# A change to a kernel

A Trainium2 kernel in raw Bass. Each change is traced through the code before it is run; then its result is given, and at the end why.

## The inputs

From the reference program:

~~~python
D_MODEL = 1024
BATCH = 1
SEQ = 256
DEPTH = 2
GRID_W = 64
N_MIXERS = 2
NORM_EPS = 1e-6
ROPE_THETA = 10000.0
RET_HEADS = 4
RET_DK = 256
RET_DV = 512
RET_QK = RET_HEADS * RET_DK
RET_V = RET_HEADS * RET_DV
RET_CHUNK = 128
ATT_HEADS = 8
ATT_KV_HEADS = 2
ATT_HD = 128
ATT_GROUP = ATT_HEADS // ATT_KV_HEADS
ATT_Q = ATT_HEADS * ATT_HD
ATT_KV = ATT_KV_HEADS * ATT_HD
Q_BLOCK = 128
D_FF = 2816
N_EXPERTS = 8
TOP_K = 2
D_FF_EXPERT = 3584
kernel_name = 'hybrid_retention_gqa_moe_adaln_encoder'
_drawn_inputs = setup_inputs
def setup_inputs(seed: int = 0) -> dict:
    key = jax.random.key(seed)
    ks = iter(jax.random.split(key, 40))
    D = D_MODEL
    def nrm(shape, scale):
        return jax.random.normal(next(ks), shape, jnp.float32) * scale
    def gain(n):
        return 1.0 + nrm((n,), 0.02)
    a = 5.0 + jnp.arange(RET_HEADS, dtype=jnp.float32)
    base_logit = jnp.log(2.0 ** a - 1.0)
    inp = {}
    inp['x'] = nrm((BATCH, SEQ, D), 1.0)
    inp['c'] = nrm((BATCH, D), 1.0)
    inp['l0_ada_w'] = nrm((D, 6 * D), 0.5 * D ** -0.5)
    inp['l0_ada_b'] = nrm((6 * D,), 0.01)
    inp['l0_norm1_g'] = gain(D)
    inp['l0_norm2_g'] = gain(D)
    inp['l0_ret_w_in'] = nrm((D, 2 * RET_QK + 2 * RET_V), D ** -0.5)
    inp['l0_ret_decay_logit'] = base_logit[None, :] + nrm((2, RET_HEADS), 0.01)
    inp['l0_ret_gn_g'] = gain(RET_V)
    inp['l0_ret_w_out'] = nrm((RET_V, D), RET_V ** -0.5)
    inp['l0_ffn_w_gate'] = nrm((D, D_FF), D ** -0.5)
    inp['l0_ffn_w_up'] = nrm((D, D_FF), D ** -0.5)
    inp['l0_ffn_w_down'] = nrm((D_FF, D), D_FF ** -0.5)
    inp['l1_ada_w'] = nrm((D, 6 * D), 0.5 * D ** -0.5)
    inp['l1_ada_b'] = nrm((6 * D,), 0.01)
    inp['l1_norm1_g'] = gain(D)
    inp['l1_norm2_g'] = gain(D)
    inp['l1_attn_w_qkv'] = nrm((D, ATT_Q + 2 * ATT_KV), D ** -0.5)
    inp['l1_attn_q_norm_g'] = gain(ATT_HD)
    inp['l1_attn_k_norm_g'] = gain(ATT_HD)
    inp['l1_attn_w_out'] = nrm((ATT_Q, D), ATT_Q ** -0.5)
    inp['l1_moe_w_router'] = nrm((D, N_EXPERTS), D ** -0.5)
    inp['l1_moe_b_router'] = nrm((N_EXPERTS,), 0.01)
    inp['l1_moe_w_gate'] = nrm((N_EXPERTS, D, D_FF_EXPERT), D ** -0.5)
    inp['l1_moe_w_up'] = nrm((N_EXPERTS, D, D_FF_EXPERT), D ** -0.5)
    inp['l1_moe_w_down'] = nrm((N_EXPERTS, D_FF_EXPERT, D), D_FF_EXPERT ** -0.5)
    inp['final_ada_w'] = nrm((D, 2 * D), 0.5 * D ** -0.5)
    inp['final_ada_b'] = nrm((2 * D,), 0.01)
    inp['final_norm_g'] = gain(D)
    return inp
def setup_inputs(seed=0):
    import zlib
    import numpy as np
    out = dict(_drawn_inputs(seed))
    spreads = {}
    factors = {'l0_ada_b': 3.97,
     'l0_norm1_g': 5.802,
     'l0_norm2_g': 5.995,
     'l0_ret_gn_g': 6.686,
     'l1_ada_b': 4.733,
     'l1_norm1_g': 8.0,
     'l1_norm2_g': 18.632,
     'l1_attn_q_norm_g': 8.0,
     'l1_attn_k_norm_g': 8.0,
     'l1_moe_b_router': 29.209,
     'final_ada_b': 4.39,
     'final_norm_g': 7.756}
    for name, (base, spread) in spreads.items():
        noise = np.random.default_rng([zlib.crc32(name.encode()), seed]).standard_normal(out[name].shape)
        drawn = base * np.exp(spread * noise) if base else spread * noise
        out[name] = jnp.asarray(drawn.astype(out[name].dtype))
    for name, factor in factors.items():
        out[name] = (out[name] * factor).astype(out[name].dtype)
    return out
~~~

## The kernel

This version passes the check below. Parts that the changes do not touch are left out, as marked.

~~~python
from contextlib import ExitStack
import numpy as np
import concourse.bass as bass
from concourse import mybir
P = 128
D = 1024
SEQ = 256
TT = SEQ // P
KT = D // P
GRID_W = 64
RH, RDK, RDV = 4, 256, 512
RQK, RV = RH * RDK, RH * RDV
# ... lines 13 to 85 left out
                c[:, cc + o:cc + o + n] = np.cos(ang[t * P:(t + 1) * P])
                c[:, cs + o:cs + o + n] = np.sin(ang[t * P:(t + 1) * P])
    c[:, C_EPS] = EPS
    c[:, C_EPS + 1:C_EPS + 1 + TT] = np.arange(SEQ).reshape(TT, P).T
    c[:, C_EPS + 3:C_EPS + 3 + TT] = np.arange(SEQ).reshape(TT, P).T - NOWHERE
    j = np.arange(P)[:, None]
    i = np.arange(SEQ)[None]
    dist = np.zeros((P, 2, TT, SEQ), np.float32)
    for jt in range(TT):
        d = i - (j + jt * P)
        dist[:, 0, jt] = np.maximum(d, 0)
        dist[:, 1, jt] = np.maximum(-d, 0)
    return c, dist.reshape(P, -1)
def encoder(nc, x, l0_ada_w, l0_ada_b, l0_norm2_g, l0_ret_w_in, l0_ret_decay_logit,
            l0_ret_gn_g, l0_ret_w_out, l0_ffn_w_gate, l0_ffn_w_up, l0_ffn_w_down, l1_ada_w, l1_ada_b,
            l1_norm1_g, l1_norm2_g, l1_attn_w_qkv, l1_attn_q_norm_g, l1_attn_k_norm_g, l1_attn_w_out,
            l1_moe_w_router, l1_moe_b_router, l1_moe_w_gate, l1_moe_w_up, l1_moe_w_down,
            final_ada_w, final_ada_b, final_norm_g, consts, dist, columns, out):
    ctx = ExitStack()
    with ctx:
        base = (nc.sbuf_base + 31) // 32 * 32 + 64
        top = [0]
        def at(name, shape, offset, dt=F32):
            return nc.alloc_sbuf_tensor_at(name, [P] + shape, dt, offset=base + 4 * offset)
        def sb(name, shape, dt=F32):
            o = top[0]
            n = int(np.prod(shape))
            top[0] = o + (n + 7) // 8 * 8
            return at(name, shape, o, dt)
        def sem(name):
            return ctx.enter_context(nc.semaphore(name))
        stage = sb("stage", [RING, UW])
        lo = at("lo", [RING, UW], 0, F32R)
        hi = sb("hi", [HRING, UW], F32R)
        ada_at = top[0]
        ada_w = sb("ada_w", [2, AK, AC])
        xT0 = at("xT0", [AK, SEQ], ada_at)
        ada_b = sb("ada_b", [AC])
        acc_at = top[0]
        ada_acc = sb("ada_acc", [2, AC])
        ada_lo = at("ada_lo", [2, AC], acc_at, F32R)
        m_at = top[0]
        mods_at = top[0]
        mods = sb("mods", [2, 3, D])
        vecs = at("vecs", [4, KT], mods_at)
        pm = at("pm", [4, KT], mods_at + 4 * KT)
        xr = at("xr", [TT, D], mods_at + 3 * D)
        xs = sb("xs", [TT, D])
        h_at = top[0]
        hs = sb("hs", [TT, D])
        gn = at("gn", [RV], h_at)
        g_at = top[0]
        normg = sb("normg", [D])
        ropet = at("ropet", [3, 256], g_at)
        xT1 = at("xT1", [AK, SEQ], g_at)
        rqk = [None] * RH
        cst = sb("cst", [C_N])
        cact = sb("cact", [KT])
        nstat = sb("nstat", [3, TT])
        ssq, root, rstd = (nstat[:, i, :] for i in range(3))
        warm = sb("warm", [8])
        declog = sb("declog", [2 * RH])
        decexp = sb("decexp", [2 * RH])
        decln = sb("decln", [2 * RH])
        gstat = sb("gstat", [8, 6])
        gmv = sb("gmv", [8, 2])
        groot = sb("groot", [8])
        grstd = sb("grstd", [8])
        comb = sb("comb", [TT, E])
        meta = sb("meta", [2 * N_TAB + 8], I32)
        R = top[0]
        KW = 256
        assert (base + 4 * R) % 128 == 64
        hT_hi = at("hT_hi", [KT, SEQ], R, F32R)
        hT_lo = at("hT_lo", [KT, SEQ], R + 8 * KW, F32R)
        squares1 = at("squares1", [TT, D], R)
        squares = at("squares", [TT, D], R + 28 * KW)
        pre_w = [at(f"pre_w{i}", [KT, 2, HALF], R + 32 * i * KW) for i in range(2)]
        proj = at("proj", [N_IN, TT, CB], R + 16 * KW)
        dst = at("dst", [2, TT * SEQ], R + 60 * KW)
        dec = at("dec", [RH, TT * SEQ], mods_at)
        rqk[0] = at("rqk0", [2, 2, SEQ], g_at)
        rqk[1] = at("rqk1", [2, 2, SEQ], R + 8 * KW)
        rqk[2] = at("rqk2", [2, 2, SEQ], R + 12 * KW)
        rqk[3] = rqk[1]
        yT_hi = at("yT_hi", [2 * KT, SEQ], R + 16 * KW, F32R)
        yT_lo = at("yT_lo", [2 * KT, SEQ], R + 32 * KW, F32R)
        yT = at("yT", [AK, SEQ], R + 28 * KW)
        finrow = at("finrow", [AC], R + 62 * KW)
        hi_f = at("hi_f", [UW], R + 48 * KW, F32R)
        fin_hi = at("fin_hi", [AC], R + 58 * KW, F32R)
        ones_r = at("ones_r", [P], R + 60 * KW, F32R)
        ada_hi = at("ada_hi", [2, AC], R + 48 * KW, F32R)
        halfsq = at("halfsq", [CB], R + 56 * KW)
        fsil = at("fsil", [TT, FCH], R + 16 * KW)
        fact = at("fact", [TT, FCH], R + 18 * KW)
        faT_hi = at("faT_hi", [2, SEQ], R + 20 * KW, F32R)
        faT_lo = at("faT_lo", [2, SEQ], R + 22 * KW, F32R)
        faT2_hi = at("faT2_hi", [2, SEQ], R + 24 * KW, F32R)
        faT2_lo = at("faT2_lo", [2, SEQ], R + 26 * KW, F32R)
        hi_q = at("hi_q", [UW], R + 36 * KW, F32R)
        oT_hi = at("oT_hi", [AH, SEQ], R, F32R)
        oT_lo = at("oT_lo", [AH, SEQ], R + 8 * KW, F32R)
        qkv = at("qkv", [TT, QKV], R + 16 * KW)
        apc = at("apc", [TT, 4 * AHD], R + 28 * KW)
        aps = at("aps", [TT, 4 * AHD], R + 32 * KW)
        aqT = at("aqT", [AH, SEQ], R + 36 * KW)
        akT = at("akT", [AKV, SEQ], R + 44 * KW)
        prob = at("prob", [2, TT, SEQ], R + 46 * KW)
        probT = at("probT", [2, TT, SEQ], R + 50 * KW)
        asq = at("asq", [TT, 4 * AHD], R + 54 * KW)
        again = at("again", [2, AHD], R + 46 * KW)
        ktab = at("ktab", [2, TT, AHD], R + 58 * KW)
        qtab = at("qtab", [2, TT, AHD], R + 62 * KW)
        ahs = at("ahs", [TT, 4, 10], R + 60 * KW)
        asm = at("asm", [AH, 4, TT], R + 61 * KW)
        hg_hi = at("hg_hi", [KT, SLOTS], R, F32R)
        hg_lo = at("hg_lo", [KT, SLOTS], R + 4 * KW, F32R)
        moe = at("moe", [TT, D], R + 8 * KW)
        hh = at("hh", [TT, D], R + 16 * KW, F32R)
        hl = at("hl", [TT, D], R + 24 * KW, F32R)
        pick = at("pick", [TT, SLOTS], R + 32 * KW, F32R)
        pick_next = at("pick_next", [TT, SLOTS], R + 33 * KW, F32R)
        put = at("put", [SEQ + 8], R + 50 * KW, F32R)
        gidx = at("gidx", [1], R + 52 * KW, I32)
        sidx = at("sidx", [1], R + 52 * KW + 8, I32)
        snext = at("snext", [1], R + 52 * KW + 16)
        ix = at("ix", [32], R + 52 * KW + 32)
        tokv = at("tokv", [TT, 16], R + 52 * KW + 64)
        yout = at("yout", [D], R + 42 * KW)
        grow = at("grow", [D], R + 16 * KW)
        ysec = [grow, normg]
        eaT2_hi = at("eaT2_hi", [4, SLOTS], R + 20 * KW, F32R)
        eaT2_lo = at("eaT2_lo", [4, SLOTS], R + 22 * KW, F32R)
        hi_n = at("hi_n", [UW], m_at, F32R)
        hi_m = at("hi_m", [UW], m_at + 3 * D, F32R)
        hi_h = at("hi_h", [UW], h_at, F32R)
        hi_r = at("hi_r", [UW], R + 24 * KW, F32R)
        esil = at("esil", [ECH], R + 34 * KW)
        eact = at("eact", [ECH], R + 36 * KW)
        eaT_hi = at("eaT_hi", [4, SLOTS], R + 38 * KW, F32R)
        eaT_lo = at("eaT_lo", [4, SLOTS], R + 40 * KW, F32R)
        dn_hi = at("dn_hi", [D], R + 42 * KW, F32R)
        dn_lo = at("dn_lo", [D], R + 46 * KW, F32R)
        dnw = [at("dnw0", [CB], R + 34 * KW), at("dnw1", [CB], R + 36 * KW)]
        wr = at("wr", [KT, E], R + 60 * KW + 128)
        wr_hl = at("wr_hl", [KT, 2 * E], R + 59 * KW, F32R)
        pos = at("pos", [TT, 2 * E], R + 57 * KW)
        rsm = at("rsm", [TT, 10, 8], R + 53 * KW)
        ridx = at("ridx", [TT, 8], R + 54 * KW, U32)
        rtab = at("rtab", [2 * N_TAB + 8], R + 55 * KW)
        rflag = at("rflag", [4, 8], R + 56 * KW)
        brt = at("brt", [E], R + 61 * KW + 128)
        assert base + 4 * (R + 64 * KW) <= nc.sbuf_usable_end, (base + 4 * (R + 64 * KW), nc.sbuf_usable_end)
        bank = ctx.enter_context(nc.psum_tensor("bank", [P, 8, 512], F32))
        fin_dram = nc.dram_tensor("fin_rows", [1, 2 * D], F32, kind="Internal").ap()
        h_dram = nc.dram_tensor("h_rows", [SEQ, D], F32, kind="Internal").ap()
        y_dram = nc.dram_tensor("y_rows", [2 * SEQ, D], F32, kind="Internal").ap()
        def in_dense(c, more):
            return c + more >= A_FF if isinstance(more, int) else True
        def split_count(c, more=0):
            return c - A_FIN - (1 if in_dense(c, more) else -1) + more
# ... lines 248 to 288 left out
        p_link = sem("p_link")
# ... lines 290 to 298 left out
        rope_done = sem("rope_done")
        gate_done = sem("gate_done")
        ln_done = sem("ln_done")
        arg_done = sem("arg_done")
        dec_done = sem("dec_done")
        qk_tr = sem("qk_tr")
        qT_done = sem("qT_done")
# ... lines 306 to 415 left out
        def _(sp):
# ... lines 417 to 435 left out
            def load_pair(b, k0, cols, more=0):
                sp.wait_ge(w_used, b + more + 1)
                dst_ap = stage[:, b % RING, :].rearrange("p (k g n) -> p k g n", k=4, g=2)
                for g, wv in enumerate((fg_v, fu_v)):
# ... lines 440 to 496 left out
                b = U_FF + 2 + 3 * q
                cols = bass.ds(it * (2 * FCH) + (q + 1) * FCH, FCH)
                load_pair(b, 0, cols, it * 6)
                load_pair(b + 1, 4, cols, it * 6)
                load(b + 2, fd_v[:, bass.ds(it * 4 + 2 * q, 2), :], it * 6)
            load_dense(0, 0)
            load_ada(A_FF, 0, l1_ada_w, l1_ada_b, 0)
            load_dense(0, 1)
            load_ada(A_FF, 1, l1_ada_w, l1_ada_b, 0)
            load_ada(A_FF + 1, 0, l1_ada_w, l1_ada_b, AC)
            with sp.Fori(0, (N_FF - 1) // 2 - 1) as it:
                for q in range(2, 4):
                    load_dense(it, q)
                    load_ada(A_FF + q - 1, 1, l1_ada_w, l1_ada_b, it * (2 * AC) + (q - 1) * AC, it * 2)
                    load_ada(A_FF + q, 0, l1_ada_w, l1_ada_b, it * (2 * AC) + q * AC, it * 2)
            load(U_QKV - 1, fd_v[:, 2 * (N_FF - 1):2 * N_FF, :])
            for k in range(6):
                if k == 3:
                    load_ada(A_AT - 1, 1, l1_ada_w, l1_ada_b, (A_AT - 1 - A_L1) * AC)
                n, kg = QKV_ORDER[k // 2], k % 2
                load(U_QKV + k, qkv_v[:, 4 * kg:4 * kg + 4, n * CB:(n + 1) * CB])
            for k in range(4):
                kg, n = k // 2, k % 2
                load(U_AOUT + k, ao_v[:, 4 * kg:4 * kg + 4, n * CB:(n + 1) * CB])
            def load_gate_up(e, b, col, more):
                for m, wv in ((0, mg_v), (2, mu_v)):
                    for g in range(2):
                        load(b + m + g, wv[e, :, 4 * g:4 * g + 4, col] if isinstance(e, int) else
                             wv[bass.ds(e, 1), :, 4 * g:4 * g + 4, col].rearrange("a p k n -> p (a k) n"), more)
            def load_down(e, b, kt, more):
                for g in range(2):
                    ks = bass.ds(kt + 2 * g, 2)
                    load(b + g, md_v[e, :, ks, :] if isinstance(e, int) else
                         md_v[bass.ds(e, 1), :, ks, :].rearrange("a p k n -> p (a k) n"), more)
            def chunks(e, more, first, last):
                with sp.Fori(first, last) as j:
                    jm = j * 6 - 6
                    load_gate_up(e, U_MOE + 4, bass.ds(j * ECH, ECH), more + jm)
                    load_down(e, U_MOE + 8, j * 4 - 4, more + jm)
            load_gate_up(0, U_MOE, slice(0, ECH), 0)
            for half in range(2):
                load_ada(A_AT, half, l1_ada_w, l1_ada_b, (A_AT - A_L1) * AC)
            chunks(0, 0, 1, 4)
            load_ada(A_AT + 1, 0, l1_ada_w, l1_ada_b, (A_AT + 1 - A_L1) * AC)
            chunks(0, 0, 4, 5)
            load_ada(A_AT + 1, 1, l1_ada_w, l1_ada_b, (A_AT + 1 - A_L1) * AC)
            chunks(0, 0, 5, N_EC)
            sp.wait_ge(r_meta, 1)
            passes = sp.value_load(meta[0:1, 2 * N_TAB:2 * N_TAB + 1], min_val=E, max_val=E + 3)
            with sp.Fori(1, passes) as w:
                e = sp.value_load(meta[0:1, bass.ds(w, 1)], min_val=0, max_val=E - 1)
                before = sp.value_load(meta[0:1, bass.ds(w - 1, 1)], min_val=0, max_val=E - 1)
                load_gate_up(e, U_MOE - 2, slice(0, ECH), w * UNITS_ITEM)
                load_down(before, U_MOE + 2, 4 * (N_EC - 1), w * UNITS_ITEM)
                chunks(e, w * UNITS_ITEM, 1, N_EC)
            last = sp.value_load(meta[0:1, bass.ds(passes - 1, 1)], min_val=0, max_val=E - 1)
            load_down(last, U_MOE - 2, 4 * (N_EC - 1), passes * UNITS_ITEM)
            sp.wait_ge(stored, 32)
        @block.gpsimd
        def _(pool):
            nc.gpsimd.memset(ada_b[:, :], 0.0).then_inc(b_zero, 1)
            n_link = [0]
            def link(ins):
                n_link[0] += 1
                ins.then_inc(p_link, 1)
                pool.wait_ge(p_link, n_link[0])
            pool.dma_start(declog[:, :], l0_ret_decay_logit.rearrange("a b -> (a b)").partition_broadcast(P)).then_inc(aux_in, 16)
            pool.wait_ge(p_sum, 2)
            pool.dma_start(gn[:, :], l0_ret_gn_g.partition_broadcast(P)).then_inc(aux_in, 16)
            pool.dma_start(dst[:, :, :], dist.rearrange("p (s n) -> p s n", s=2)).then_inc(aux_in, 16)
            def rotate(x1, x2, co, si, shape, tmp, last):
                ta, tb, tc = (t.rearrange(shape[0], **shape[1]) for t in tmp)
                nc.gpsimd.tensor_tensor(ta, x1, co, ALU.mult)
                nc.gpsimd.tensor_tensor(tb, x2, si, ALU.mult)
                nc.gpsimd.tensor_tensor(tc, x1, si, ALU.mult)
                link(nc.gpsimd.tensor_tensor(x2, x2, co, ALU.mult))
                nc.gpsimd.tensor_tensor(x1, ta, tb, ALU.subtract)
                ins = nc.gpsimd.tensor_tensor(x2, x2, tc, ALU.add)
# ... lines 575 to 581 stand in the diff
                    for f in range(2):
# ... lines 583 to 590 stand in the diff
                for t in range(TT):
                    g = proj[:, 8 + h, t, :]
                    nc.gpsimd.tensor_tensor(g, g, gn[:, h * RDV:(h + 1) * RDV], ALU.mult).then_inc(gate_done, 1)
            pool.wait_ge(sc_done, 1)
            pool.dma_start(normg[:, :], l0_norm2_g.partition_broadcast(P)).then_inc(g_in, 16)
            pool.wait_ge(scale_done, 2)
            pool.dma_start(normg[:, :], l1_norm1_g.partition_broadcast(P)).then_inc(g_in, 16)
            pool.wait_ge(scale_done, 3)
            pool.dma_start(again[:, 0, :], l1_attn_q_norm_g.partition_broadcast(P)).then_inc(aux_in, 16)
            pool.dma_start(again[:, 1, :], l1_attn_k_norm_g.partition_broadcast(P)).then_inc(aux_in, 16)
            pool.dma_start(wr[:, :, :], l1_moe_w_router.rearrange("(k p) e -> p k e", p=P)).then_inc(r_in, 16)
            pool.dma_start(brt[:, :], l1_moe_b_router.partition_broadcast(P)).then_inc(r_in, 16)
            pool.wait_ge(row_out, 16 * 4)
            pool.wait_ge(aux_in, 80)
            for n, tab in ((1, ktab), (0, qtab)):
                gain = again[:, n, :].rearrange("p (f s i) -> p f s i", f=2, s=2)
                for i, c0 in enumerate((C_AC, C_AS)):
                    for t in range(TT):
                        trig = cst[:, c0 + t * 64:c0 + (t + 1) * 64].rearrange("p (f i) -> p f i", f=2)
                        nc.gpsimd.tensor_tensor(tab[:, i, t, :].rearrange("p (f s i) -> p f s i", f=2, s=2), gain,
                                                trig.unsqueeze(2).to_broadcast([P, 2, 2, 32]), ALU.mult).then_inc(tab_done, 1)
            pool.wait_ge(tr_done, 12)
            pool.dma_start(normg[:, :], l1_norm2_g.partition_broadcast(P)).then_inc(g_in, 16)
            pool.wait_ge(resid, 3 * 4)
            pool.dma_start(mods[:, 0, 0, :], fin_dram[0, 0:D].partition_broadcast(P)).then_inc(row_in, 16)
            pool.dma_start(mods[:, 0, 1, :], fin_dram[0, D:2 * D].partition_broadcast(P)).then_inc(row_in, 16)
            pool.wait_ge(scale_done, 4)
            pool.dma_start(normg[:, :], final_norm_g.partition_broadcast(P)).then_inc(g_in, 16)
            pool.wait_ge(r_mm, 1)
            nc.gpsimd.memset(moe[:, :, :], 0.0).then_inc(m_zero, 1)
            yv = y_dram.rearrange("(r t p) d -> r p t d", r=2, p=P)
            pool.wait_ge(m_zero, 1)
            for r in range(2):
                pool.dma_start(yv[r], moe[:, :, :]).then_inc(y_zero, 16)
            pool.wait_ge(hrow_out, 32)
            pool.wait_ge(r_meta, 1)
            passes = pool.value_load(meta[0:1, 2 * N_TAB:2 * N_TAB + 1], min_val=E, max_val=E + 3)
            pool.wait_ge(put_done, 1)
            link(nc.gpsimd.tensor_scalar(snext[:, 0:1], ix[:, 16:17], float(NOWHERE), None, ALU.add))
            nc.gpsimd.tensor_copy(sidx[:, 0:1], snext[:, 0:1]).then_inc(sidx_done, 1)
            pool.wait_ge(y_zero, 32)
            with pool.Fori(1, passes) as w:
                e = pool.value_load(meta[0:1, bass.ds(w, 1)], min_val=0, max_val=E - 1)
                pool.wait_ge(put_done, w)
                pool.wait_ge(sidx_done, w)
                nc.gpsimd.tensor_copy(snext[:, 0:1], ix[:, bass.ds(e, 1)]).then_inc(snext_done, 1)
                nc.gpsimd.tensor_copy(gidx[:, 0:1], ix[:, 8:9]).then_inc(gidx_done, 1)
                pool.wait_ge(gidx_done, w)
                pool.wait_ge(g_tr, w)
                pool.wait_ge(snext_done, w * 2 - 1)
                pool.sem_inc(grow_free, 1)
                nc.gpsimd.indirect_dma_start(out=grow[:, :], out_offset=None, in_=h_dram[:, :],
                                             in_offset=bass.IndirectOffsetOnAxis(ap=gidx[:, 0:1].bitcast(U32), axis=0)
                                             ).then_inc(grow_in, 16)
                nc.gpsimd.tensor_scalar(snext[:, 0:1], snext[:, 0:1], float(NOWHERE), None, ALU.add).then_inc(snext_done, 1)
                pool.wait_ge(dn_out, w)
                pool.sem_inc(y_go, 1)
                nc.gpsimd.indirect_dma_start(out=y_dram[:, :],
                                             out_offset=bass.IndirectOffsetOnAxis(ap=sidx[:, 0:1].bitcast(U32), axis=0),
                                             in_=yout[:, :], in_offset=None, bounds_check=2 * SEQ - 1, oob_is_err=False
                                             ).then_inc(y_out, 16)
                pool.wait_ge(y_out, w * 16)
                pool.wait_ge(snext_done, w * 2)
                pool.sem_inc(y_sent, 1)
                nc.gpsimd.tensor_copy(sidx[:, 0:1], snext[:, 0:1]).then_inc(sidx_done, 1)
            pool.wait_ge(g_tr, passes)
            pool.sem_inc(grow_free, 1)
            pool.wait_ge(scale_done, 5)
            m = pool.value_load(meta[0:1, 2 * N_TAB + 1:2 * N_TAB + 2], min_val=0, max_val=3) * UNITS_ITEM
            for t in range(TT):
                for r, dst_ap in enumerate((moe[:, t, :], ysec[t][:, :])):
                    pool.wait_ge(w_used, m + (RING + U_END - 36 + 6 * (2 * t + r)))
                    pool.sem_inc(y_go, 1)
                    pool.dma_start(dst_ap, yv[r, :, t, :]).then_inc(y_in, 16)
                pool.wait_ge(y_in, 32 * t + 32)
                nc.gpsimd.tensor_scalar(moe[:, t, :], moe[:, t, :], rsm[:, t, 5, 2:3], None, ALU.mult)
                link(nc.gpsimd.tensor_scalar(ysec[t][:, :], ysec[t][:, :], rsm[:, t, 5, 3:4], None, ALU.mult))
                nc.gpsimd.tensor_tensor(moe[:, t, :], moe[:, t, :], ysec[t][:, :], ALU.add).then_inc(y_sum, 1)
        @block.scalar
        def _(act):
# ... lines 671 to 688 left out
            def norm(s, after=(0, 0), tiles=(0, 1)):
# ... lines 690 to 697 left out
                for i, t in enumerate(tiles):
                    act.wait_ge(s_link, n_link[0] - len(tiles) + 1 + i)
                    nc.scalar.activation(root[:, t:t + 1], ssq[:, t:t + 1], ACT.Sqrt, scale=1.0 / D, bias=eps).then_inc(root_done, 1)
            def high_T(s, tiles=(0, 1)):
                for i in range(2 * tiles[0], 2 * tiles[-1] + 2):
                    act.wait_ge(tr_done, 4 * s + i + 1)
                    t, g = i // 2, i % 2
                    nc.scalar.copy(hT_hi[:, 4 * g:4 * g + 4, t * P:(t + 1) * P],
                                   bank[:, 4 + i, :].rearrange("p (k n) -> p k n", k=4)).then_inc(hT_hi_done, 1)
            act.wait_ge(c_in, 16)
            nc.scalar.activation(cact[:, :], vecs[:, 0, :], ACT.Silu).then_inc(c_act, 1)
            act.wait_ge(const_in, 16)
            nc.scalar.activation(warm[:, 0:1], eps, ACT.Sqrt)
            for t in range(TT):
                act.wait_ge(x_in[t], 16)
                nc.scalar.activation(bank[:, 5:7, :].rearrange("p b n -> p (b n)"), xs[:, t, :], ACT.Square,
                                     accum_out=ssq[:, t:t + 1]).then_inc(s_link, 1)
                n_link[0] += 1
                act.wait_ge(s_link, n_link[0])
                nc.scalar.activation(root[:, t:t + 1], ssq[:, t:t + 1], ACT.Sqrt, scale=1.0 / D, bias=eps).then_inc(root_done, 1)
            for t in range(TT):
                act.wait_ge(p_rstd, t + 1)
                nc.scalar.activation(xr[:, t, :], xs[:, t, :], ACT.Copy, scale=rstd[:, t:t + 1]).then_inc(xr_done, 1)
            act.wait_ge(xr_tr, 1)
            for n, b in enumerate((5, 6, 3, 7)):
                nc.scalar.copy((xT0, xT1)[n // 2][:, 2 * (n % 2):2 * (n % 2) + 2, :],
                               bank[:, b, :].rearrange("p (k n) -> p k n", k=2)).then_inc(xT_out, 1)
            def high_pre(half):
                act.wait_ge(p_col, half + 1)
                act.wait_ge(xT_out, 4)
                for k in range(AK):
                    j = AK * half + k
                    nc.scalar.activation(hT_hi[:, j, :], (xT0, xT1)[half][:, k, :], ACT.Identity, scale=pm[:, 1, j:j + 1],
                                         bias=pm[:, 0, j:j + 1]).then_inc(h0_hi, 1)
            PAIRS = [(0, 1), (2, 4), (5, 6)]
            def take_chunk(cc):
                act.wait_ge(w_used, RING + U_RET + in_ends(cc) + 1)
                for t in range(TT):
                    src = bank[:, PAIRS[cc % 3][t], :]
                    if cc < 8:
                        ins = nc.scalar.copy(proj[:, cc, t, :], src)
                    else:
                        ins = nc.scalar.activation(proj[:, cc, t, :], src, ACT.Silu)
                ins.then_inc(proj_out, 1)
            def q_take(h):
                act.wait_ge(qk_tr, 2 * h + 1)
                if h == 3:
                    act.wait_ge(sc_done, 2)
                nc.scalar.copy(rqk[h][:, 0], bank[:, 4 if h else 7, :].rearrange("p (k n) -> p k n", k=2)).then_inc(qT_done, 1)
            def k_take(h):
                act.wait_ge(qk_tr, 2 * h + 2)
                nc.scalar.copy(rqk[h][:, 1], bank[:, 5 if h else 0, :].rearrange("p (k n) -> p k n", k=2)).then_inc(kT_done, 1)
            def decay(h):
                act.wait_ge(arg_done, h + 1)
                nc.scalar.activation(dec[:, h], dec[:, h], ACT.Exp, scale=-1.0).then_inc(dec_done, 1)
            act.wait_ge(w_first, 16)
            nc.scalar.copy(hi[:, 0, 0:UW // 2], stage[:, 0, 0:UW // 2]).then_inc(hi_half, 1)
            act.wait_ge(w_load[0], 32)
            nc.scalar.copy(hi[:, 0, UW // 2:UW], stage[:, 0, UW // 2:UW]).then_inc(hi_done, 1)
            high_pre(0)
            for u in range(1, 4):
                high(U_RET + u)
            high_pre(1)
            for u in range(4, 2 * N_IN + 1):
                cc = u // 2 - 2 if u >= 10 else u - 6
                high(U_RET + u)
                if 6 <= u < 9 or 10 <= u and u % 2 == 0:
                    take_chunk(cc)
                if u == 11:
                    ada_take(0, mod_at(2 * D))
                if u >= 14 and u % 2 == 0:
                    c = (u - 12) // 2
                    ada_take(c, mod_at(2 * D + c * AC))
                if u == 6:
                    act.wait_ge(aux_in, 48)
                    link(nc.scalar.activation(decexp[:, :], declog[:, :], ACT.Exp, scale=-1.0))
                    nc.scalar.activation(decln[:, :], decexp[:, :], ACT.Ln, bias=1.0).then_inc(ln_done, 1)
                if u == 10:
                    for h in range(RH):
                        decay(h)
            q_take(0)
            k_take(0)
            high(U_ROUT + 1)
            take_chunk(N_IN - 1)
            nc.scalar.activation(warm[:, 4:5], eps, ACT.Sqrt)
            q_take(1)
            k_take(1)
            def g_roots(h):
                act.wait_ge(mv_done, h + 1)
                i = slice(2 * h, 2 * h + 2)
                nc.scalar.activation(groot[:, i], gmv[:, i, 1], ACT.Sqrt, bias=eps).then_inc(groot_done, 1)
            def y_take(h):
                act.wait_ge(y_done, 2 * h + 2)
                act.wait_ge(st_done, 2 * h + 2)
                for t in range(TT):
                    nc.scalar.copy(proj[:, 4 + h, t, :], bank[:, (7, 2)[t], :]).then_inc(yraw_done, 1)
            def y_high(h):
                for t in range(TT):
                    act.wait_ge(y_tr, 2 * h + t + 1)
                    nc.scalar.copy(yT_hi[:, 4 * h:4 * h + 4, t * P:(t + 1) * P],
                                   bank[:, 4 + t, :].rearrange("p (k n) -> p k n", k=4)).then_inc(yT_hi_done, 1)
            ada_take(A_IN - 1, mod_at(2 * D + (A_IN - 1) * AC))
            y_take(0)
            g_roots(0)
            q_take(2)
            k_take(2)
            y_take(1)
            g_roots(1)
            y_high(0)
            high(U_ROUT + 2)
            q_take(3)
            k_take(3)
            y_take(2)
            g_roots(2)
            y_high(1)
            y_take(3)
            g_roots(3)
            y_high(2)
            high(U_ROUT + 3)
            high(U_ROUT + 4)
            high(U_ROUT + 5)
            y_high(3)
            def fin_take(a):
                if a:
                    act.wait_ge(row_out, 16 * a)
                ada_take(A_FIN + a, finrow[:, :])
                act.wait_ge(a_out, 1 + A_FIN + a + 1)
                act.dma_start(fin_dram[0:1, a * AC:(a + 1) * AC], finrow[0:1, :]).then_inc(row_out, 16)
            nc.scalar.copy(ones_r[:, :], ones)
            ada_high(A_FIN)
            high(U_ROUT + 6)
            fin_take(0)
            ada_high(A_FIN + 1)
            high(U_ROUT + 7)
            high(U_FF)
            high(U_FF + 1)
            fin_take(1)
            fin_take(2)
            def half_square(t, n):
                act.wait_ge(resid, 1 + 2 * t + n)
                cols = slice(n * CB, (n + 1) * CB)
                link(nc.scalar.activation(halfsq[:, :], xs[:, t, cols], ACT.Square, accum_out=gstat[:, t, n:n + 1]))
            nc.scalar.activation(warm[:, 1:2], eps, ACT.Sqrt)
            for t in range(TT):
                half_square(t, 0)
                link(nc.scalar.activation(gstat[:, 4 + t, 0:1], gstat[:, t, 0:1], ACT.Identity, scale=1.0 / D, bias=eps))
                half_square(t, 1)
                nc.scalar.activation(root[:, t:t + 1], gstat[:, t, 1:2], ACT.Sqrt, scale=1.0 / D,
                                     bias=gstat[:, 4 + t, 0:1]).then_inc(root_done, 1)
                high_T(1, (t,))
            def f_silu_step(cc):
                act.wait_ge(w_used, RING + U_FF + 2 if isinstance(cc, int) and cc == 0 else cc * 3 + (RING + U_FF + 1))
                act.wait_ge(f_act, cc)
                nc.scalar.activation(fsil[:, :, :], bank[:, 0:2, 0:FCH], ACT.Silu).then_inc(f_silu, 1)
            def f_high_act(cc, dst=faT_hi):
                act.wait_ge(f_tr, cc + 1)
                nc.scalar.copy(dst[:, :, :], bank[:, 2, :].rearrange("p (k n) -> p k n", k=2)).then_inc(f_hi, 1)
            def f_chunk(it, q, pair):
                b = U_FF + 2 + 3 * q
                cc = it * 2 + 1 + q
                high(b, it * 6, it)
                if pair:
                    ada_high(A_FF + q - 2, it * 2)
                f_silu_step(cc - 1)
# ... lines 862 to 1087 left out
        def _(dve):
# ... lines 1089 to 1224 left out
            def decay_arg(h):
                link(nc.vector.tensor_scalar(dec[:, h], dst[:, 0], decln[:, h:h + 1], None, ALU.mult))
                nc.vector.scalar_tensor_tensor(out=dec[:, h], in0=dst[:, 1], scalar=decln[:, RH + h:RH + h + 1],
                                               in1=dec[:, h], op0=ALU.mult, op1=ALU.add).then_inc(arg_done, 1)
            for u in range(6, 2 * N_IN):
# ... lines 1230 to 1232 left out
                elif u == 8:
                    dve.wait_ge(ln_done, 1)
                    dve.wait_ge(aux_in, 48)
                    for h in range(RH):
# ... lines 1237 to 1738 left out
                dve.wait_ge(scat, i + 1)
                nc.vector.tensor_tensor(xs[:, t, cols], xs[:, t, cols], bank[:, (6, 4)[t] + n, :], ALU.add).then_inc(resid, 1)
            weigh_down(0)
            low_down(0)
            weigh_down(1)
            add_down(0)
            low_down(1)
            for i in range(1, 4):
                add_down(i)
            norm(4, (15, 16))
        @block.tensor
        def _(pe):
            mm = nc.tensor.matmul
            def ada_sum(c, more=0):
                pe.wait_ge(a_acc, c + 1 + more)
                pe.wait_ge(a_out, c + 1 + more)
                mm(bank[:, 3, :], ones, ada_acc[:, c % 2, :], start=True, stop=True).then_inc(a_sum, 1)
            def ada_split_sum(c, more=0):
                pe.wait_ge(a_lo, split_count(c, more))
                pe.wait_ge(a_out, c + 1 + more)
                mm(bank[:, 3, :], ones_r[:, :], high_sum(c, more), start=True, stop=False)
                mm(bank[:, 3, :], ones_r[:, :], ada_lo[:, c % 2, :], start=False, stop=True).then_inc(a_sum, 1)
            def keep_busy(n, b):
                for _ in range(n):
                    mm(bank[:, b, 0:P], ones, ident, start=True, stop=True)
            def turn(s, tiles=(0, 1), halves=None):
                for i in range(2 * tiles[0], 2 * tiles[-1] + 2):
                    t, g = i // 2, i % 2
                    if halves is not None and g == 0:
                        pe.wait_ge(h_half, halves + t + 1)
                    else:
                        pe.wait_ge(h_ready, 2 * s + t + 1)
                    for k in range(4):
                        kt = 4 * g + k
                        ins = nc.tensor.transpose(bank[:, 4 + i, k * P:(k + 1) * P], hs[:, t, kt * P:(kt + 1) * P], ident)
                    ins.then_inc(tr_done, 1)
            def three(dst_ap, a_hi, a_lo, w_hi, w_lo, first, last):
                mm(dst_ap, a_hi, w_hi, start=first, stop=False)
                mm(dst_ap, a_hi, w_lo, start=False, stop=False)
                return mm(dst_ap, a_lo, w_hi, start=False, stop=last)
            def unit(b, nk, more=0):
                pe.wait_ge(lo_done, b + 1 + more)
                h = hi_of(b).rearrange("p (k n) -> p k n", k=nk)
                l = lo[:, b % RING, :].rearrange("p (k n) -> p k n", k=nk)
                return h, l
            def product(b, more, nk, k0, lhs_hi, lhs_lo, dsts, first, last, hT_from=None, tell=False, each=None, between=None):
                h, l = unit(b, nk, more)
                for t, dst_ap in enumerate(dsts):
                    if t and between is not None:
                        between()
                    if hT_from is not None:
                        pe.wait_ge(hT_done, 4 * hT_from + 2 * t + k0 // 4 + 1)
                    for k in range(nk):
                        if t == 0 and each is not None:
                            pe.wait_ge(each, k0 + k + 1)
                        tok = slice(t * P, (t + 1) * P)
                        ins = three(dst_ap, lhs_hi[:, k0 + k, tok], lhs_lo[:, k0 + k, tok], h[:, k, :], l[:, k, :],
                                    first and k == 0, last and k == nk - 1)
                    if tell and t == 0:
                        ins.then_inc(t0_done, 1)
                ins.then_inc(w_used, 1)
            pe.wait_ge(const_in, 16)
            def sum_pre(half):
                pe.wait_ge(p_acc, half + 1)
                for j in range(2 * AK):
                    ins = mm(bank[:, COL_BANK[half], j:j + 1], pre_sum(half)[:, j // AK, (j % AK) * P:(j % AK + 1) * P],
                             ones[:, 0:1], start=True, stop=True)
                ins.then_inc(p_sum, 1)
            def turn_x():
                for t in range(TT):
                    pe.wait_ge(xr_done, t + 1)
                    for k in range(KT):
                        b = ((5, 6), (3, 7))[k // AK][k % AK // 2]
                        o = (k % 2) * SEQ + t * P
                        ins = nc.tensor.transpose(bank[:, b, o:o + P], xr[:, t, k * P:(k + 1) * P], ident)
                ins.then_inc(xr_tr, 1)
            def sum_second():
                pe.wait_ge(xT_out, 4)
# ... lines 1817 to 1822 stand in the diff
                    for k in range(2):
                        for t in range(TT):
                            o = (h % 2) * RDK + k * P
                            ins = nc.tensor.transpose(bank[:, bk, k * SEQ + t * P:k * SEQ + (t + 1) * P],
                                                      proj[:, n + h // 2, t, o:o + P], ident)
                    ins.then_inc(qk_tr, 1)
            def turn_first():
                pe.wait_ge(rope_done, 1)
                turn_qk(0, 7, 0)
            PAIRS = [(0, 1), (2, 4), (5, 6)]
            keep_busy(8, 0)
            turn_x()
            keep_busy(24, 0)
            sum_pre(0)
            keep_busy(8, 0)
            for u in range(2 * N_IN):
                cc, kg = in_unit(u)
                if kg == 0 and u >= 6:
                    pe.wait_ge(proj_out, cc + 1)
                product(U_RET + u, 0, 4, 4 * kg, hT_hi, hT_lo, [bank[:, PAIRS[cc % 3][t], :] for t in range(TT)],
                        kg == 0, kg == 1, each=h0_done if u in (0, 3) else None,
                        between={2: sum_second, 2 * N_IN - 1: turn_first}.get(u))
                if u == 8:
                    ada_sum(0)
                if u >= 11 and u % 2:
                    ada_sum((u - 9) // 2)
            def scores(h):
                pe.wait_ge(qT_done, h + 1)
                pe.wait_ge(kT_done, h + 1)
                if h:
                    pe.wait_ge(s_done, h)
                for jt in range(TT):
                    for k in range(2):
                        ins = mm(bank[:, 6, jt * SEQ:(jt + 1) * SEQ], rqk[h][:, 1, k, jt * P:(jt + 1) * P],
                                 rqk[h][:, 0, k, :], start=(k == 0), stop=(k == 1))
                ins.then_inc(sc_done, 1)
            def values(h):
                pe.wait_ge(s_done, h + 1)
                if h:
                    pe.wait_ge(st_done, 2 * h)
                    pe.wait_ge(yraw_done, 2 * h)
                for t in range(TT):
                    for jt in range(TT):
                        ins = mm(bank[:, (7, 2)[t], :], dec[:, h, jt * SEQ + t * P:jt * SEQ + (t + 1) * P],
                                 proj[:, 4 + h, jt, :], start=(jt == 0), stop=(jt == TT - 1))
                    ins.then_inc(y_done, 1)
            def turn_y(h):
                for t in range(TT):
                    pe.wait_ge(gated, 2 * h + t + 1)
                    pe.wait_ge(yT_done, 2 * h)
                    for k in range(4):
                        ins = nc.tensor.transpose(bank[:, 4 + t, k * P:(k + 1) * P], proj[:, 8 + h, t, k * P:(k + 1) * P], ident)
                    ins.then_inc(y_tr, 1)
            OUT = [(0, 1), (6, 7)]
            def out_half(i, t):
                n, kg = OUT_ORDER[i]
                h, l = unit(U_ROUT + i, 4)
                pe.wait_ge(yT_done, 2 * kg + t + 1)
                tok = slice(t * P, (t + 1) * P)
                for k in range(4):
                    ins = three(bank[:, OUT[n][t], :], yT_hi[:, 4 * kg + k, tok], yT_lo[:, 4 * kg + k, tok], h[:, k, :], l[:, k, :],
                                kg == 0 and k == 0, kg == 3 and k == 3)
                if t:
                    ins.then_inc(w_used, 1)
                elif i == 7:
                    ins.then_inc(t0_done, 1)
            def out_unit(i):
                for t in range(TT):
                    out_half(i, t)
            pe.wait_ge(proj_out, 3 + N_IN)
            scores(0)
            turn_qk(1, 4, 5)
            values(0)
            scores(1)
            turn_qk(2, 4, 5)
            values(1)
            pe.wait_ge(kT_done, 3)
            turn_y(0)
# ... lines 1901 to 1915 left out
            pe.wait_ge(st_done, 2 * RH)
            pe.wait_ge(yraw_done, 2 * RH)
# ... lines 1918 to 2279 left out
~~~

## The check

Each version is built for the chip and then run in the instruction-level simulator with its race detector on. The run must end, and the outputs must be finite and agree with the reference within bounds. A version can fail by a data race, a semaphore race, a deadlock, NaN or inf, wrong values, a read of memory that it has not written, or a refusal by the build. The simulator fills memory that was never written with NaN and refuses most reads of bytes that still belong to an earlier tile. The race detector takes semaphore waits and drains, with what follows from them, as order. Queue order serves between TensorE's matmuls and transposes, except in the row-tile case below; on another engine it does not order a compute instruction's write after an earlier compute instruction's read, whatever the distance. It also counts as data races, when nothing orders them, two engines on one PSUM bank and 32-partition quadrant, reads included; two matmuls from different row tiles of one tiling mode into one bank and quadrant; and two Pool instructions in which different Q7 cores both read or both write the same 16 partitions, the cores being counted from each operand's start partition. A wait on an engine's compute instruction covers its earlier compute instructions. Most reads of SBUF or PSUM bytes last written under another tensor's name are refused, padding included.

## Change 1, to the kernel above

~~~diff
--- before.py
+++ after.py
@@ -164,6 +164,7 @@
         proj = at("proj", [N_IN, TT, CB], R + 16 * KW)
         dst = at("dst", [2, TT * SEQ], R + 60 * KW)
         dec = at("dec", [RH, TT * SEQ], mods_at)
+        ropet2 = at("ropet2", [3, 256], R + 60 * KW)
         rqk[0] = at("rqk0", [2, 2, SEQ], g_at)
         rqk[1] = at("rqk1", [2, 2, SEQ], R + 8 * KW)
         rqk[2] = at("rqk2", [2, 2, SEQ], R + 12 * KW)
@@ -575,7 +576,9 @@
                 link(ins)
             pool.wait_ge(h0_done, 2 * AK)
             pool.wait_ge(table_in, 16)
-            for q in range(4):
+            for i, q in enumerate((0, 2, 1, 3)):
+                if i == 2:
+                    pool.wait_ge(arg_done, RH)
                 pool.wait_ge(proj_out, 3 + q + 1)
                 for t in range(TT):
                     v = proj[:, q, t, :].rearrange("p (h f s i) -> p h f s i", h=2, f=2, s=2)
@@ -583,8 +586,9 @@
                         co = cst[:, C_RC + (t * 2 + f) * 64:C_RC + (t * 2 + f + 1) * 64].unsqueeze(1).to_broadcast([P, 2, 64])
                         si = cst[:, C_RS + (t * 2 + f) * 64:C_RS + (t * 2 + f + 1) * 64].unsqueeze(1).to_broadcast([P, 2, 64])
                         rotate(v[:, :, f, 0, :], v[:, :, f, 1, :], co, si, ("p (h i) -> p h i", dict(h=2)),
-                               [ropet[:, i, 0:128] for i in range(3)], False)
-            pool.nop().then_inc(rope_done, 1)
+                               [(ropet if i < 2 else ropet2)[:, z, 0:128] for z in range(3)], False)
+                if i % 2:
+                    pool.nop().then_inc(rope_done, 1)
             pool.wait_ge(aux_in, 48)
             for h in range(RH):
                 pool.wait_ge(proj_out, 3 + 8 + h + 1)
@@ -778,6 +782,7 @@
             q_take(0)
             k_take(0)
             high(U_ROUT + 1)
+            act.wait_ge(rope_done, 2)
             take_chunk(N_IN - 1)
             nc.scalar.activation(warm[:, 4:5], eps, ACT.Sqrt)
             q_take(1)
@@ -1817,6 +1822,7 @@
                 sum_pre(1)
             def turn_qk(h, q_bank, k_bank):
                 if h > 1:
+                    pe.wait_ge(rope_done, 2)
                     pe.wait_ge(qT_done, h)
                     pe.wait_ge(kT_done, h)
                 for n, bk in ((0, q_bank), (2, k_bank)):
~~~

### Trace

1. Hunks in order.
   - Hunk 1 adds the name `ropet2`, `[3, 256]` F32 at `R + 60 * KW`, inside an existing region.
   - Hunk 2 makes the Pool rotation order 0, 2, 1, 3, with `pool.wait_ge(arg_done, RH)` at i == 2.
   - Hunk 3 uses `ropet` for i < 2 and `ropet2` after, and increments `rope_done` at i = 1 and i = 3.
   - Hunk 4 adds `act.wait_ge(rope_done, 2)` before `take_chunk(N_IN - 1)`.
   - Hunk 5 adds `pe.wait_ge(rope_done, 2)` in `turn_qk` for h > 1.

2. Which bytes does `ropet2` share? It spans R+60*KW to R+63*KW. `dst` holds 2*512 = 1024 floats, R+60*KW to R+64*KW. `proj` starts at R+16*KW. With N_IN = 12 (6144 columns in chunks of 512) each chunk takes 1024 floats = 4*KW, so `proj[:, 11]` lies at R+60*KW to R+64*KW. `ones_r` (R+60*KW) and `finrow` (R+62*KW) come later. Total space is unchanged.

3. Can Pool overwrite `dst` while the decay arguments still read it? DVE reads `dst[:, 0]` and `dst[:, 1]` in `decay_arg(h)`, and each second instruction increments `arg_done`. Pool waits for 4 before its first `ropet2` write, so h = 3 has completed and a wait on it covers the earlier ones. The DMA that filled `dst` precedes those reads through `dve.wait_ge(aux_in, 48)`. Both directions are ordered.

4. Can act write `proj[:, 11]` over live scratch? `take_chunk(11)` writes both token tiles. Before it stands the new `act.wait_ge(rope_done, 2)`. The second nop is issued at i = 3, after the last rotation's `link(ins)`, whose wait holds Pool until the final add has finished; the earlier subtract is covered. The Trainium skill's PSUM page warns that an increment on a trailing nop is not a completion signal, but here the wait on `p_link` precedes the nop, so it fires after completion. Lines around the `last` branch are partly left out; the printed `link(ins)` belongs to the path for `last` False, which the call still passes. Act's later `ones_r` and `finrow` work follows this wait too.

5. Does each read of `ropet2` see its own bytes? `rotate` writes ta, tb and tc at `[:, z, 0:128]` for z = 0, 1, 2, links on the next product, then reads the same 128 columns. Nothing reads columns 128 to 255. The comprehension variable is `z`, so `i` remains the pass index. All operands are SBUF and start at partition 0, legal for Pool with each core on its own partitions. The closing link of one rotation orders the next one's scratch writes.

6. Does the early `rope_done` = 1 expose anything? Passes i = 0, 1 rotate proj 0 and 2. `turn_first` handles h = 0, reading `proj[:, 0]` and `proj[:, 2]`; h = 1 has h//2 = 0 and reads the same two. Pool is then writing proj 1 and 3, disjoint bytes. For h = 2 and 3, h//2 = 1 gives proj 1 and 3, and the added PE wait for 2 stands ahead.

7. `rqk[0]` at `g_at` overlays `ropet`: `q_take(0)` and `k_take(0)` can now write there while Pool is in passes 2 and 3. Those passes use `ropet2`; the earlier `ropet` reads finished before nop one, and the chain runs rope_done, PE, `qk_tr`, act. No collision remains there.

8. Bank 0 in `turn_first`, now possibly earlier: the previous reader is `take_chunk(9)`, issued at act u = 22, before `high(U_RET + 23)`. PE has already passed `lo_done` for unit 23, whose low part depends on that high part. Does an early transpose meet bank 0 in use? No, chunk 9 is evacuated by then. Bank 7 is outside PAIRS, and its `xT` copy finished under `xT_out`. Chunk 11 uses banks 5 and 6.

9. Deadlock by hand. Pool waits `proj_out` 4, 6, then `arg_done` 4, then 5, 7. Chunks 0 to 3 leave act by u = 10. Act itself needs `arg_done` 4 in `decay` at u = 10, without any `rope_done`. Act reaches `q_take(0)` needing only `rope_done` 1, then its wait for 2 needs only Pool work already released. PE's `proj_out` 15 comes after that. No cycle.

10. `rope_done` is raised only by Pool nops in program order, so each threshold has one increment to meet it. Further waiters in omitted lines cannot be judged.

11. Weighing: nothing found fails. The riskiest new access is `ropet2` inside `proj[:, 11]` and `dst`; `pool.wait_ge(arg_done, RH)` closes its start and `act.wait_ge(rope_done, 2)` its end. The forecast is a pass.

Verdict before the run: it passes the check (chance of passing: 88 in 100).

### Result

The version passed the check. It also gave the right result on a Trainium2 chip.

## Why change 1 passed

A near version failed with a data race:

~~~text
RaceCondition: Single-core race (core 0)
WRITE(rqk0_89) without proper synchronization with prior op READ(ropet_65) which is Pool instruction #104, but this WRITE is only synchronized with Pool instructions through #57.
Prior Instruction I-1120 :  PL TensorTensor wait:S[p_link]>=31 out=[dt.float32@proj_86_set+3712:[[12288, 128], [256, 2], [1, 64]]] in=[dt.float32@ropet_65_set:[[768, 128], [1, 128]], dt.float32@ropet_65_set+256:[[768, 128], [1, 128]]] op=AluOpType.subtract 
Current Instruction I-1450 : ACT TensorCopy wait:S[qk_tr]>=1 out=[dt.float32@rqk0_89_set:[[1024, 128], [1, 512]]] in=[dt.float32@bank_set+3584:[[4096, 128], [1, 512]]]  update:S[qT_done]++1
~~~

From that version to this one:

~~~diff
--- before.py
+++ after.py
@@ -165,4 +165,5 @@
         dst = at("dst", [2, TT * SEQ], R + 60 * KW)
         dec = at("dec", [RH, TT * SEQ], mods_at)
+        ropet2 = at("ropet2", [3, 256], R + 60 * KW)
         rqk[0] = at("rqk0", [2, 2, SEQ], g_at)
         rqk[1] = at("rqk1", [2, 2, SEQ], R + 8 * KW)
@@ -577,4 +578,6 @@
             pool.wait_ge(table_in, 16)
             for i, q in enumerate((0, 2, 1, 3)):
+                if i == 2:
+                    pool.wait_ge(arg_done, RH)
                 pool.wait_ge(proj_out, 3 + q + 1)
                 for t in range(TT):
@@ -584,5 +587,5 @@
                         si = cst[:, C_RS + (t * 2 + f) * 64:C_RS + (t * 2 + f + 1) * 64].unsqueeze(1).to_broadcast([P, 2, 64])
                         rotate(v[:, :, f, 0, :], v[:, :, f, 1, :], co, si, ("p (h i) -> p h i", dict(h=2)),
-                               [ropet[:, z, 0:128] for z in range(3)], False)
+                               [(ropet if i < 2 else ropet2)[:, z, 0:128] for z in range(3)], False)
                 if i % 2:
                     pool.nop().then_inc(rope_done, 1)
@@ -780,4 +783,5 @@
             k_take(0)
             high(U_ROUT + 1)
+            act.wait_ge(rope_done, 2)
             take_chunk(N_IN - 1)
             nc.scalar.activation(warm[:, 4:5], eps, ACT.Sqrt)
~~~

Raising `rope_done` after two passes lets `turn_first` transpose early, so `q_take(0)` can write `rqk[0]` while Pool still rotates chunks 1 and 3. `rqk0` and `ropet` both start at `g_at`.

The near version kept `[ropet[:, z, 0:128] for z in range(3)]` in every pass. Its message names exactly that pair: Pool #104, a subtract reading `ropet_65`, against I-1450, ACT writing `rqk0_89`, ordered only through Pool #57. The output offset 3712 is 3*1024 + 512 + 128: chunk 3, second token tile, f = 1, so the last pass.

`(ropet if i < 2 else ropet2)` moves the late passes off those bytes, and the first nop follows the last `ropet` read.

The new scratch at `R + 60 * KW` overlays `dst` and `proj[:, 11]`. `pool.wait_ge(arg_done, RH)` holds Pool until all four decay arguments have read `dst`. `act.wait_ge(rope_done, 2)` holds the write of chunk 11 until the last rotation ends. No shown run removes either of these two waits alone (not run).

The deciding rule is the check's: overlapping accesses on two engines, at least one of them a write, need an order from waits or drains, with what follows from them. The message supplies the instance. The version also gave the right result on the chip.

The trace in hindsight. The forecast was right. Step 7 decided it: it names the `g_at` overlay that the near version hit; steps 3 and 4 close the new overlay.

Step 4 is false in "Lines around the `last` branch are partly left out" and "belongs to the path for `last` False". The kernel listing prints `link(ins)` directly after the `ins = ...` add, at the depth of the body of `rotate`, with no branch. Its conclusion stands: two links per rotation, 16 rotations, 32 links; the message's `p_link` value 31 fits the last rotation's first link.

Step 2's N_IN = 12 rests on left-out lines; the message's row of 12288 = 12*1024 bears it out. Step 8's dependence of unit 23's low part on its high part, and step 10's unseen waiters, rest on left-out lines; the pass shows no fault there.

To carry over. When a semaphore is raised earlier so that a consumer can start, check which buffers overlaying the producer's scratch that consumer's chain will write, and if the scratch moves, order its first write after the old bytes' readers and the next writer after its last use.
